# A change to a kernel

A Trainium2 kernel in raw Bass. Each change is traced through the code before it is run; then its result is given, and at the end why.

## The inputs

From the reference program:

~~~python
D_MODEL = 1024
BATCH = 1
SEQ = 256
DEPTH = 4
HEAD_DIM = 64
ROT_DIM = HEAD_DIM // 4
ROPE_THETA = 500000.0
N_MIXERS = 3
A_HEADS = D_MODEL // HEAD_DIM
A_KV_HEADS = 4
A_WINDOW = 128
WIN_BLK = 128
B_HEADS = D_MODEL // HEAD_DIM
B_GROUPS = ((128, 1), (512, 4), (2048, 16))
C_HEADS = D_MODEL // HEAD_DIM
MOBA_BLOCK = 256
MOBA_TOPK = 3
MOBA_QCHUNK = 16
D_FF = ((8 * D_MODEL + 3 * 256 - 1) // (3 * 256)) * 256
DN_ALPHA = (2 * DEPTH) ** 0.25
DN_BETA = (8 * DEPTH) ** -0.25
LN_EPS = 1e-5
NEG = -1e30
DEPTH_2 = 2
MEM_TOKENS = 256
N_BRANCH = 4
BRANCH_DIM = 512
CONV_DIM = 512
CONV_WIDTH = 3
DSA_HEADS = 8
DSA_HEAD_DIM = 64
IDX_HEADS = 8
IDX_DIM = 64
TOPK_MAX = 256
Q_BLOCK = 128
HG_HEADS = 4
HG_DK = 128
HG_DV = 128
HG_CHUNK = 64
MEM_HEADS = 4
MEM_HEAD_DIM = 128
ROT_DIM_2 = DSA_HEAD_DIM // 4
FFN_DIM = ((8 * D_MODEL // 3 + 255) // 256) * 256
EPS = 1e-6
IN_COLS = sum(SPLIT_SIZES)
_drawn_inputs = setup_inputs
def setup_inputs(seed=0):
    out = dict(first_inputs(seed))
    for name, value in second_inputs(seed + 1).items():
        if name != "x":
            out[name + "_2"] = value
    return out
def setup_inputs(seed=0):
    import zlib
    import numpy as np
    out = dict(_drawn_inputs(seed))
    spreads = {}
    factors = {'a_b_qkv': 2.876,
     'a_sinks': 5.562,
     'dsa_q_norm_2': 8.0,
     'dsa_k_norm_2': 8.0,
     'hgrn_lower_bounds_2': 4.111,
     'hgrn_out_norm_2': 5.581,
     'mem_norm_2': 8.0,
     'mem_q_norm_2': 8.0,
     'mem_k_norm_2': 8.0,
     'norm_ffn_2': 2.752}
    for name, (base, spread) in spreads.items():
        noise = np.random.default_rng([zlib.crc32(name.encode()), seed]).standard_normal(out[name].shape)
        drawn = base * np.exp(spread * noise) if base else spread * noise
        out[name] = __import__('jax').numpy.asarray(drawn.astype(out[name].dtype))
    for name, factor in factors.items():
        out[name] = (out[name] * factor).astype(out[name].dtype)
    return out
~~~

## The kernel

This version passes the check below. Parts that the changes do not touch are left out, as marked.

~~~python
from contextlib import ExitStack
import concourse.bass as bass
from concourse import mybir
import numpy as np
F32 = mybir.dt.float32
F32R = mybir.dt.float32r
I32 = mybir.dt.int32
ALU = mybir.AluOpType
ACT = mybir.ActivationFunctionType
AX = mybir.AxisListType
P = 128
SEQ, D = 256, 1024
T = SEQ // P
KC = D // P
NW = 512
# ... lines 16 to 19 left out
HD, ROT = 64, 16
# ... lines 21 to 26 left out
BY = -HD ** -0.5
# ... lines 28 to 32 left out
HG, HGD, HGC = 4, 128, 64
# ... lines 34 to 42 left out
class Steps:
    def __init__(self, eng, sem):
        self.eng, self.sem, self.n = eng, sem, 0
    def did(self, ins):
        ins.then_inc(self.sem, 1)
        self.n += 1
    def settle(self, but=0):
        self.eng.wait_ge(self.sem, self.n - but)
def build(nc, x_in, positions, ln_g, ln_b, a_w_qkv, a_b_qkv, a_sinks, a_w_o, a_b_o, b_w_qkv, b_w_o, c_w_qkv, c_w_o,
# ... lines 52 to 54 left out
    with ctx:
        def sb(name, shape, dt=F32):
            return ctx.enter_context(nc.sbuf_tensor(name, shape, dt))
        def sem(name):
            return ctx.enter_context(nc.semaphore(name))
# ... lines 60 to 68 left out
        yt_hi = sb("yt_hi", [P, 4, SEQ], F32R)
        yt_lo_at = -(-nc.sbuf_base // 32) * 32
        yt_lo = sb("yt_lo", [P, 4, SEQ], F32R)
# ... lines 72 to 98 left out
        dlo = nc.alloc_sbuf_tensor_at("dlo", [P, 2, 2, D], F32R, offset=dn_off)
        dhi_at = {(0, 0): dn_off + 16 * D, (0, 1): dn_off + 20 * D, (1, 0): dn_off + 24 * D, (1, 1): sm_at + 4 * D}
        dhi = {q: nc.alloc_sbuf_tensor_at(f"dhi{q[0]}{q[1]}", [P, D], F32R, offset=at) for q, at in dhi_at.items()}
# ... lines 102 to 104 left out
        abo = arena[:, 5120:6144]
        def blk(i, n=1024):
            return arena[:, i * 1024:i * 1024 + n]
        pflat = pts[:, :, :].rearrange("p a b -> p (a b)")
        sqr, rtmp = pflat[:, 0:1024], pflat[:, 1024:1536].rearrange("p (k c) -> p k c", k=4)
        smflat = sm[:, :, :].rearrange("p a b -> p (a b)")
        mem_gain, mix_gain = smflat[:, 0:D], pflat[:, 0:D]
        hyc = smflat[:, 0:1024].rearrange("p (t c) -> p t c", t=T)
        hid = tok[:, 0].rearrange("p t c -> p (t c)").rearrange("p (b t f) -> p b t f", b=2, t=T)
        silu_g = tok[:, 1].rearrange("p t c -> p (t c)")[:, 0:T * FN].rearrange("p (t f) -> p t f", t=T)
        relu2 = blk(7).rearrange("p (b h s) -> p b h s", b=2, h=2)
        dist = blk(0, SEQ).bitcast(I32)
        dwork = blk(1, SEQ).bitcast(I32)
        rope_pos = blk(2, 2 * T).bitcast(I32).rearrange("p (b t) -> p b t", b=2)
        freq = blk(2)[:, 16:16 + HALF]
        rwork = blk(3, 6 * 2 * T * HALF).rearrange("p (k c) -> p k c", k=6)
        CH = NCH * HG
        HSTATE = [blk(0)[:, 0:512], blk(0)[:, 512:1024], blk(2)[:, 0:512]]
        def chunked(i):
            return blk(i).rearrange("p (c s) -> p c s", s=HGC)
        def headed(i):
            return blk(i).rearrange("p (h s) -> p h s", s=SEQ)
        def tiled(i):
            return blk(i).rearrange("p (t c) -> p t c", t=T)
        banks = {n: ctx.enter_context(nc.psum_tensor(f"bank_{n}", [P, 512], F32))
                 for n in ("L0", "L1", "S0", "S1", "T0", "T1", "O0", "O1")}
        LB, SB, TB, OB = (["L0", "L1"], ["S0", "S1"], ["T0", "T1"], ["O0", "O1"])
        QB = SB + LB
        ACC = [["S0", "S1"], ["O0", "O1"]]
        raw_full = [[sem(f"raw_full{q}_{h}") for h in range(2)] for q in range(SLOTS)]
        hi_done, lo_done = sem("hi_done"), sem("lo_done")
        lin_done = sem("lin_done")
        aev, dev = sem("act_evacuated"), sem("dve_evacuated")
# ... lines 138 to 143 stand in the diff
        thi_done, tlo_done = sem("thi_done"), sem("tlo_done")
        turn_done = sem("turn_done")
        rope_done = sem("rope_done")
        s_done = sem("s_done")
        ttr_done, nb_done = sem("ttr_done"), sem("nb_done")
        p_done = sem("p_done")
        pt_done, pt_act_done, rl_done = sem("pt_done"), sem("pt_act_done"), sem("rl_done")
        pv_done, o_done = sem("pv_done"), sem("o_done")
        var_done, rstd_done = sem("var_done"), sem("rstd_done")
        x_ready = sem("x_ready")
        in_full, out_full = sem("in_full"), sem("out_full")
        loaded, late_loaded = sem("loaded"), sem("late_loaded")
        gb_full, rows_full = sem("gb_full"), sem("rows_full")
        const_done = sem("const_done")
        trig = sem("trig")
        rel_done, rel_used = sem("rel_done"), sem("rel_used")
        sel_done = sem("sel_done")
        conv_done = sem("conv_done")
        hg_act, hg_dve, hg_pe = sem("hg_act"), sem("hg_dve"), sem("hg_pe")
        dve_step, act_step, pool_step = sem("dve_step"), sem("act_step"), sem("pool_step")
        stages = []
        chunks = []
        lin_at, fin = {}, {}
        n = dict(lin=0, w=0, d=0, aev=0, dev=0, tp=0, sg=0, turn=0, rope=0, seg=0, unit=0, stat=0, ffn=0, gb=0,
                 xr=0, h=0, ttr=0, p=0, pt=0, pta=0, nb=0, rel=0, conv=0, hga=0, hgd=0, hgp=0, sel=0, inn=0)
        def add(kind, **kw):
            st = dict(kind=kind, at=dict(n), deferred=False, **kw)
            stages.append(st)
            return st
        def load_gains(rows, after):
            add("gains", rows=rows, after=after)
            n["gb"] += len(rows)
        def split(src, ready, dst, nkc=KC, inside=False):
# ... lines 177 to 180 left out
            return (tlo_done, [[st["at"]["sg"] + k // 2 + 1 for k in range(nkc)]] * T, dst)
# ... lines 182 to 187 left out
        def renorm(norm, dst, alpha, lhs=None, weights=None, bias=False):
            st = add("renorm", norm=norm, dst=dst, alpha=alpha, lhs=lhs, bias=bias, w=n["w"], gbv=n["gb"],
                     rows=x if norm == "layer" else r, second=second[0] if lhs else None,
                     when=[(x_ready, n["xr"] + t + 1) for t in range(T)])
            second[0] = None
            if lhs:
                for half in range(2):
                    chunks.append(([(0, cols(weights, half * NW, (half + 1) * NW))], KC, NW))
                for t in range(T):
                    for half in range(2):
                        finishes(n["w"] + half, t, t == T - 1)
# ... lines 199 to 207 left out
            return (tlo_done, [[st["at"]["sg"] + 2 * t + k // 4 + 1 for k in range(KC)] for t in range(T)], (xt_hi, xt_lo))
        def linear(lhs, loads, ncols, evac, nkc=KC, turned=False, func=ACT.Copy, narrow=None, after=(),
# ... lines 210 to 212 left out
            chunks.append((loads, nkc, ncols))
# ... lines 214 to 221 left out
        def pair(lhs, loads, evac, kws):
            st = add("pair", lhs=lhs, second=second[0], evac=evac, w=n["w"],
                     two=[dict(evac=evac, w=n["w"] + q, ncols=NW, turned=False, narrow=None, func=ACT.Copy, **kw)
                          for q, kw in enumerate(kws)])
            second[0] = None
            for ld in loads:
                chunks.append((ld, KC, NW))
# ... lines 229 to 249 left out
        def headnorm(buf, nh, hd, gain, after, gate=None):
# ... lines 251 to 254 left out
        def attention(units, ready, first, behind, lead=2, in_twos=False, fill=(), ps=sm, rounds=0, shared=False):
# ... lines 256 to 262 left out
            for i, u in enumerate(units):
# ... lines 264 to 267 left out
                for row, (pieces, _, _) in enumerate(u["rows"]):
                    for mask, products in pieces:
# ... lines 270 to 272 left out
                        u["pieces"].append((row, off, width, bank, used, mask, products))
# ... lines 274 to 277 left out
                u["nb"] = n["nb"] + 1 if len(u["pieces"]) > len(u["rows"]) else None
# ... lines 279 to 294 left out
        def ffn(lhs, w_up, w_dn, alpha, evacuate=False, mem=None):
# ... lines 296 to 299 left out
            for j in range(FJ):
                chunks.append((("ffn", w_up, j), KC, NW))
# ... lines 302 to 310 left out
        def rows_of(src, when):
            st = add("rows", rows=src, when=when)
# ... lines 313 to 315 left out
            return (tlo_done, [[st["at"]["sg"] + 2 * t + k // 4 + 1 for k in range(KC)] for t in range(T)], (xt_hi, xt_lo))
# ... lines 317 to 334 left out
        def head_ap(buf, h, c0, c1):
            return buf[HD * (h % 2):HD * (h % 2) + HD, h // 2, c0:c1]
# ... lines 337 to 339 left out
        for i in range(DEPTH):
            kind, j = i % 3, i // 3
            if kind == 0:
# ... lines 343 to 345 left out
                add("abias", j=j, after=[x_is if i == 0 else (down_done, n["d"])])
# ... lines 347 to 349 left out
                def heads(tk):
                    return tk.rearrange("p t (h d) -> p t h d", d=HD)
# ... lines 352 to 371 left out
                for h in range(16):
                    kv, rows = h // 4, []
                    for t in range(T):
                        m, nk = causal(1, t)
                        rows.append(([(m, [(head_ap(qT, h, t * P, t * P + P),
                                            kT[HD * (h % 2):HD * (h % 2) + HD, kv, 0:nk], nk)])],
                                     [vv[:, s, kv * HD:kv * HD + HD] for s in range(nk // P)],
                                     r[:, t, h * HD:h * HD + HD]))
                    units.append(dict(rows=rows, dv=HD, sink=(j, h)))
                o_is = attention(units, [(turn_done, n["turn"]), (dev, n["dev"])], first, behind, in_twos=True)
                wo, bias = a_w_o[j], True
            elif kind == 1:
# ... lines 384 to 386 left out
                def b_cols(which, g, half):
                    c0 = (g * 3 + which) * D + half * NW
                    return [(0, cols(b_w_qkv[j], c0, c0 + NW))]
                for half in range(2):
                    pend, todo = [], [(w, g) for g in range(3) for w in range(2)] + [(2, g) for g in range(3)]
                    if half == 0:
# ... lines 393 to 395 left out
                        q_ok = rope(dsts[0].rearrange("p t (h d) -> p t h d", d=HD), 8, 0, is_in[0])
                        pair_end()
                        k_ok = rope(dsts[1].rearrange("p t (h d) -> p t h d", d=HD), 8, 0, is_in[1])
                        turn(dsts[0], q_ok, qT[0], by=BY)
                        pend, todo = [(dsts[1], k_ok, kT[0], 4, 1.0)], todo[2:]
                    for which, g in todo:
# ... lines 402 to 405 left out
                        st = linear(lhs, b_cols(which, g, half), NW, "act", dst=dst, after=after)
                        done = (aev, n["aev"])
                        if which < 2:
                            ok = rope(dst.rearrange("p t (h d) -> p t h d", d=HD), 8, 0, done)
# ... lines 410 to 413 left out
                    for pair_ in range(4):
                        for t, h in [(t, h) for t in range(T) for h in (2 * pair_, 2 * pair_ + 1)]:
                            hh = half * 8 + h
# ... lines 417 to 420 left out
                            rows = [(pieces, [vv[g][:, s, h * HD:h * HD + HD] for g in range(3) for s in range(nk // P)],
                                     r[:, t, hh * HD:hh * HD + HD])]
                            units.append(dict(rows=rows, dv=HD, sink=None))
                    o_is = attention(units, [(aev, n["aev"])], (turn_done, n["turn"]), [st], lead=1, in_twos=True, shared=True)
                wo, bias = b_w_o[j], False
            else:
# ... lines 427 to 433 left out
                ok = rope(dsts[0].rearrange("p t (h d) -> p t h d", d=HD), 8, 0, is_in[0])
                pair_end()
                ok2 = rope(dsts[1].rearrange("p t (h d) -> p t h d", d=HD), 8, 0, is_in[1])
                turn(dsts[0], ok, qT[:, 0:4], by=BY)
                pend = [(dsts[1], ok2, qT[:, 4:8], 4, BY)]
                for c in range(2, 6):
                    which, half = c // 2, c % 2
                    dst = vv[:, :, half * NW:(half + 1) * NW] if which == 2 else next_tok()
# ... lines 442 to 444 left out
                    done = (aev, n["aev"])
                    if which < 2:
                        ok = rope(dst.rearrange("p t (h d) -> p t h d", d=HD), 8, 0, done)
                    for f in pend:
                        turn(*f)
                    pend = [(dst, ok, (qT, kT)[which][:, 4 * half:4 * half + 4], 4, (BY, 1.0)[which])] if which < 2 else []
                units = []
                for h in range(16):
                    rows = []
                    for t in range(T):
                        m, nk = causal(0, t)
                        rows.append(([(m, [(head_ap(qT, h, t * P, t * P + P), head_ap(kT, h, 0, nk), nk)])],
                                     [vv[:, s, h * HD:h * HD + HD] for s in range(nk // P)],
                                     r[:, t, h * HD:h * HD + HD]))
                    units.append(dict(rows=rows, dv=HD, sink=None))
# ... lines 460 to 480 left out
        for l in range(DEPTH2):
# ... lines 482 to 498 left out
            def gate(branch, half, dst, inside=None):
                linear(lhs, w_cols(C_GATE + branch * D + half * NW), NW, "act", dst=dst, func=ACT.Sigmoid, inside=inside,
                       after=[(dev, n["dev"]), (rope_done, n["rope"])])
                return (dst, n["aev"])
            def lift(branch, ylhs, half, held, first=False):
                gtk, gate_is = held
                linear(ylhs, [(0, cols(w_lift[l, branch], half * NW, (half + 1) * NW))], NW, "lift", nkc=4,
                       gate=gtk, gate_is=gate_is, half=half, first=first, into=(SB, OB)[half])
# ... lines 507 to 510 left out
            linear((tlo_done, [[n["sg"] - 4] * KC] * T, (xt_hi, xt_lo)), [(0, cols(mem_w_kv[l], NW, 2 * NW))], NW, "act",
# ... lines 512 to 514 left out
            i_ok = rope(heads_of(tb, HD), 8, 1, is_in[0])
# ... lines 516 to 521 left out
            headnorm(kd[:, :, 0:HD].rearrange("p t (h d) -> p t h d", d=HD), 1, HD, gains[:, l, 64:128], small_ok)
            rope(kd.rearrange("p t (h e) -> p t h e", e=128)[:, :, :, 0:HD], 2, 1, small_ok)
# ... lines 524 to 541 left out
            for h in range(4):
                units.append(dict(dv=128, sink=None, rows=[
# ... lines 544 to 547 left out
            ylhs = split(ym, o_is, (yt_hi, yt_lo), nkc=4)
# ... lines 549 to 553 left out
            headnorm(heads_of(tc, HD), 8, HD, gains[:, l, 0:64], dq_in)
            gate_1 = gate(1, 1, ta)
            q_ok = rope(heads_of(tc, HD), 8, 1, dq_in)
# ... lines 557 to 563 left out
            for h in range(8):
                rows = []
                for t in range(T):
                    nk = P * (t + 1)
                    rows.append(([(sel[:, t, 0:nk], [(head_ap(dqT, h, t * P, t * P + P),
                                                      kkT[HD * (h % 2):HD * (h % 2) + HD, 0, 0:nk], nk)])],
                                 [dvv[:, s, :] for s in range(t + 1)], yb[:, t, h * HD:h * HD + HD]))
                units.append(dict(rows=rows, dv=HD, sink=None))
            o_is = attention(units, [(aev, small_ok[1])], (turn_done, n["turn"]), [], in_twos=True, fill=fill,
                             ps=ps2)
            ylhs = split(yb, o_is, (yt_hi, yt_lo), nkc=4, inside=True)
# ... lines 575 to 585 left out
            ylhs = (conv_done, [[n["conv"]] * 4] * T, (yt_hi, yt_lo))
# ... lines 587 to 616 left out
            ylhs = split(hyc, y_ok, (yt_hi, yt_lo), nkc=4, inside=True)
# ... lines 618 to 620 left out
            add("lifts", lhs=ylhs, rows=second[0], held=(gate_0, gate_1), w=n["w"])
            for half in range(2):
                chunks.append(([(0, cols(w_lift[l, 2], half * NW, (half + 1) * NW))], 4, NW))
            for t in range(T):
                for half in range(2):
                    finishes(n["w"] + half, t, t == T - 1)
# ... lines 627 to 636 left out
        for w, (loads, _, _) in enumerate(chunks):
            count[w % SLOTS] += 16 * (2 if loads[0] == "ffn" else len(loads))
            full.append(count[w % SLOTS])
# ... lines 640 to 643 left out
        def filled(fill, i, steps):
            per, total = T * KC, T * KC * len(fill)
            a, b = total * i // steps, total * (i + 1) // steps
            return [(st, max(a - q * per, 0), min(b - q * per, per)) for q, st in enumerate(fill)
# ... lines 648 to 650 left out
        def split_at(fill, i, steps):
            for q, st in enumerate(fill):
# ... lines 653 to 663 left out
        def _(sp):
            for t_, pos in enumerate((positions, positions_2)):
# ... lines 666 to 669 left out
            def load(w):
# ... lines 671 to 673 left out
                for h in range(2):
                    ks = slice(h * nkc // 2, (h + 1) * nkc // 2)
# ... lines 676 to 691 left out
            for st in stages:
# ... lines 693 to 698 left out
                elif st["kind"] == "ffn":
                    w0, d0 = st["w"], st["d"]
                    wd = st["wd"].rearrange("(j k p) n -> p (j k) n", k=2, p=P)
                    def down(j):
                        d = d0 + j
                        if d >= 2:
                            sp.wait_ge(down_done, d - 1)
                        sp.dma_start(draw[:, d % 2, :, :], wd[:, 2 * j:2 * j + 2, :]).then_inc(draw_full[d % 2], 16)
# ... lines 707 to 709 left out
                    down(0)
                    down(1)
                    load_upto(w0 + 3)
                    for j in range(1, FJ - 2):
                        load_upto(w0 + j + 3)
                        down(j + 1)
                    down(FJ - 1)
# ... lines 717 to 722 left out
        def _(pool):
# ... lines 724 to 744 left out
            for st in stages:
                if st["kind"] == "gains":
# ... lines 747 to 749 left out
                    for k, row in enumerate(st["rows"]):
                        pool.dma_start(gb[:, k, :], row.partition_broadcast(P)).then_inc(gb_full, 16)
                elif st["kind"] == "late_loads":
                    for l in range(DEPTH2):
                        for k, (g, o, w) in enumerate(((dsa_q_norm, 0, 64), (dsa_k_norm, 64, 64), (hg_out_norm, 128, 128),
# ... lines 755 to 797 left out
        def _(act):
            step = Steps(act, act_step)
            splitting = [0]
            def split_hi(w, halves=(0, 1)):
# ... lines 802 to 806 left out
                for h in halves:
                    ks = slice(h * nkc // 2, (h + 1) * nkc // 2)
# ... lines 809 to 826 left out
            def evacuated(st, t, bank):
# ... lines 828 to 832 left out
                elif st["narrow"]:
                    kd, dvv = st["narrow"]
                    step.did(act.activation(kd[:, t, 0:HD], ps[:, 0:HD], ACT.Copy))
                    step.did(act.activation(dvv[:, t, :], ps[:, 64:128], ACT.Copy))
                    step.did(act.activation(kd[:, t, 128:128 + HD], ps[:, 128:192], ACT.Copy))
# ... lines 838 to 844 left out
            for st in stages:
# ... lines 846 to 872 left out
                elif st["kind"] == "lifts":
                    split_upto(st["w"] + 2)
                    rows_hi(st["rows"], 0)
                elif st["kind"] == "ahead":
                    split_upto(st["w"])
                elif st["kind"] == "pair":
                    a, b = st["two"]
# ... lines 880 to 889 left out
                elif st["kind"] == "pair_end":
                    if st["of"]["evac"] == "act":
                        evacuated(st["of"]["two"][1], 1, LB[1])
# ... lines 893 to 908 left out
                elif st["kind"] == "attention":
                    U = st["units"]
                    def exps(i):
# ... lines 912 to 916 left out
                        for row in range(len(u["rows"])):
                            mine = [q for q in u["pieces"] if q[0] == row]
                            q = slice(mine[0][1], mine[-1][1] + mine[-1][2])
                            if u["sink"]:
                                q = slice(q.start - (row == 0), q.stop + (row > 0))
# ... lines 922 to 924 left out
                    def copies(i):
                        u, k = U[i], at["unit"] + i
                        for q, (c0, c1) in enumerate(u["turns"]):
# ... lines 928 to 933 left out
                    def evacuate(i):
# ... lines 935 to 937 left out
                        for row, (_, _, o) in enumerate(u["rows"]):
# ... lines 939 to 957 left out
                elif st["kind"] == "ffn":
                    w0, d0 = st["w"], st["d"]
                    then, mem_split = st["then"], st["mem_split"]
                    def hi_down(j):
                        d = d0 + j
                        act.wait_ge(draw_full[d % 2], 16 * (d // 2 + 1))
                        if d >= 2:
                            act.wait_ge(down_done, d - 1)
                        for k in range(2):
                            act.activation(dhi[d % 2, k][:, :], draw[:, d % 2, k, :], ACT.Copy).then_inc(dhi_done, 1)
# ... lines 968 to 971 left out
                    def hidden_hi(j, t=None):
                        q = at["tp"] + j + (t == 1)
                        ts = slice(0, SEQ) if t is None else slice(t * P, (t + 1) * P)
                        act.wait_ge(tp_done, q + 1)
                        act.activation(yt_hi[:, 2 * (j % 2):2 * (j % 2) + 2, ts], turned_rows(q, t), ACT.Copy) \
# ... lines 977 to 1009 left out
                elif st["kind"] == "select":
# ... lines 1011 to 1013 left out
                    for e in range(4 * T):
# ... lines 1015 to 1019 left out
                        act.activation(relu2[:, k % 2, :, 0:nk],
                                       banks[SB[(at["seg"] + e) % 2]][:, :].rearrange("p (h s) -> p h s", s=SEQ)[:, :, 0:nk],
                                       ACT.Relu, scale=HD ** -0.5).then_inc(rel_done, 1)
# ... lines 1023 to 1068 left out
        def _(dve):
            step = Steps(dve, dve_step)
            splitting = [0]
            def split_lo(w, halves=(0, 1)):
# ... lines 1073 to 1075 left out
                for h in halves:
                    ks = slice(h * nkc // 2, (h + 1) * nkc // 2)
# ... lines 1078 to 1084 left out
            def rows_lo(st, t):
                for g in range(2):
                    q = st["at"]["tp"] + 2 * t + g
                    dst = (slice(None), slice(4 * g, 4 * g + 4), slice(t * P, (t + 1) * P))
                    dve.wait_ge(thi_done, st["at"]["sg"] + 2 * t + g + 1)
                    dve.tensor_tensor(xt_lo[dst], banks[TB[q % 2]][:, :].rearrange("p (k s) -> p k s", s=P),
                                      xt_hi[dst].bitcast(F32), ALU.subtract).then_inc(tlo_done, 1)
            def group_lo(st, g):
                hi, lo = st["dst"]
                dve.wait_ge(thi_done, st["at"]["sg"] + g + 1)
                dve.tensor_tensor(lo[:, 2 * g:2 * g + 2, :],
                                  banks[TB[(st["at"]["tp"] + g) % 2]][:, :].rearrange("p (k s) -> p k s", s=SEQ),
                                  hi[:, 2 * g:2 * g + 2, :].bitcast(F32), ALU.subtract).then_inc(tlo_done, 1)
            def add_residual(st, t, h):
                dst, cs = st["dst"], slice(h * NW, (h + 1) * NW)
# ... lines 1100 to 1102 left out
                else:
                    ps = banks[ACC[t][h]]
# ... lines 1105 to 1151 left out
            def biased(st, t, bank):
# ... lines 1153 to 1158 left out
                kd = st["tk"][:, t, :].rearrange("p (h e d) -> p h e d", e=2, d=HD)
                for e in range(2):
                    step.did(dve.tensor_tensor(kd[:, :, e, :], ps[:, 0:256].rearrange("p (h d) -> p h d", d=HD),
                                               abias[:, c0:c0 + 256].rearrange("p (h d) -> p h d", d=HD), ALU.add))
# ... lines 1163 to 1172 left out
            def lifted(w, t, half, bank, held, first=False):
                gate, gate_is = held
                h0 = half * NW
# ... lines 1176 to 1183 left out
            for st in stages:
# ... lines 1185 to 1228 left out
                elif st["kind"] == "masks":
# ... lines 1230 to 1232 left out
                    for g, dil in enumerate(DILATIONS[1:]):
# ... lines 1234 to 1250 left out
                elif st["kind"] == "linear":
# ... lines 1252 to 1257 left out
                    for t in range(T):
                        if st["evac"] == "bias":
                            biased(st, t, LB[t])
                        elif st["evac"] == "lift":
                            lifted(st["w"], t, st["half"], st["into"][t], (st["gate"], st["gate_is"]), st["first"])
                elif st["kind"] == "lifts":
# ... lines 1264 to 1266 left out
                    for half in range(2):
                        lifted(w + half, 0, half, (SB, OB)[half][0], st["held"][half])
                    split_lo(w + 2, (1,))
                    lifted(w, 1, 0, SB[1], st["held"][0])
                    rows_lo(st["rows"], 0)
# ... lines 1272 to 1274 left out
                elif st["kind"] == "pair":
                    a, b = st["two"]
# ... lines 1277 to 1292 left out
                elif st["kind"] == "pair_end":
                    if st["of"]["evac"] == "bias":
                        biased(st["of"]["two"][1], 1, LB[1])
                elif st["kind"] == "renorm":
# ... lines 1297 to 1315 left out
                    else:
                        dve.wait_ge(down_done, at["d"])
# ... lines 1318 to 1327 left out
                elif st["kind"] == "rope":
# ... lines 1329 to 1335 left out
                    for q, (a, b) in enumerate(((x1, cs), (x2, sn), (x2, cs), (x1, sn))):
# ... lines 1337 to 1340 left out
                elif st["kind"] == "dup":
                    dve.wait_ge(rope_done, at["rope"])
                    dve.tensor_copy(st["buf"][:, :, :, HD:2 * HD], st["buf"][:, :, :, 0:HD]).then_inc(rope_done, 1)
# ... lines 1344 to 1396 left out
                elif st["kind"] == "attention":
                    U = st["units"]
                    if at["sel"]:
                        dve.wait_ge(sel_done, at["sel"])
                    def maxima(i):
                        u, k = U[i], at["unit"] + i
                        count = len(u["rows"])
# ... lines 1404 to 1408 left out
                        for q, (row, off, width, bank, b0, m, products) in enumerate(u["pieces"]):
# ... lines 1410 to 1421 left out
                    def copies(i):
# ... lines 1423 to 1425 left out
                        for q, (c0, c1) in enumerate(u["turns"]):
# ... lines 1427 to 1431 left out
                    def reciprocal(i):
                        u, k = U[i], at["unit"] + i
                        count = len(u["rows"])
# ... lines 1435 to 1447 left out
                elif st["kind"] == "ffn":
                    w0, d0 = st["w"], st["d"]
                    then, mem_split = st["then"], st["mem_split"]
                    def lo_down(j):
                        d = d0 + j
                        for k in range(2):
                            dve.wait_ge(dhi_done, 2 * d + k + 1)
                            dve.tensor_tensor(dlo[:, d % 2, k, :], draw[:, d % 2, k, :], dhi[d % 2, k][:, :].bitcast(F32),
                                              ALU.subtract).then_inc(dlo_done, 1)
# ... lines 1457 to 1461 left out
                    def hidden_lo(j, t=None):
                        q = j + (t == 1)
                        ts = slice(0, SEQ) if t is None else slice(t * P, (t + 1) * P)
                        dst = (slice(None), slice(2 * (j % 2), 2 * (j % 2) + 2), ts)
                        dve.wait_ge(thi_done, at["sg"] + q + 1)
                        dve.tensor_tensor(yt_lo[dst], turned_rows(at["tp"] + q, t), yt_hi[dst].bitcast(F32), ALU.subtract) \
                           .then_inc(tlo_done, 1)
                    def add_rows(t):
                        for h in range(2):
                            q = slice(h * NW, (h + 1) * NW)
                            dve.scalar_tensor_tensor(out=x[:, t, q], in0=x[:, t, q], scalar=st["alpha"],
                                                     in1=banks[ACC[t][h]][:, :], op0=ALU.mult, op1=ALU.add).then_inc(dev, 1)
# ... lines 1474 to 1525 left out
                    if st["evacuate"]:
                        dve.wait_ge(down_done, d0 + FJ)
# ... lines 1528 to 1544 left out
                elif st["kind"] == "conv_end":
                    dve.wait_ge(*st["after"])
                    dve.wait_ge(conv_done, at["conv"])
                    step.did(dve.tensor_copy(yt_hi[:, :, :], headed(3)))
                    step.settle()
                    dve.tensor_tensor(yt_lo[:, :, :], headed(3), yt_hi[:, :, :].bitcast(F32), ALU.subtract) \
# ... lines 1551 to 1585 left out
                elif st["kind"] == "decayed":
# ... lines 1587 to 1596 left out
                    for q, dst in enumerate((1, 3)):
# ... lines 1598 to 1602 left out
                elif st["kind"] == "hgrn":
# ... lines 1604 to 1613 left out
                    for c, bank in ((1, "O1"), (2, "S0")):
                        dve.wait_ge(hg_pe, hp + T + 1 + c)
                        dve.wait_ge(hg_dve, hd_ + k + 2 + T + c)
                        for h in range(HG):
                            q = slice(h * P, (h + 1) * P)
# ... lines 1619 to 1660 left out
        def _(pe):
# ... lines 1662 to 1665 left out
            def turn_rows(st, t):
                pe.wait_ge(*st["when"][t])
                for g in range(2):
# ... lines 1669 to 1671 left out
                    for k in range(4):
                        c0 = (4 * g + k) * P
                        mm = pe.transpose(banks[name][:, k * P:(k + 1) * P], st["rows"][:, t, c0:c0 + P], ident[:, :])
                    mm.then_inc(tp_done, 1)
                    held[name] = (tlo_done, st["at"]["sg"] + 2 * t + g + 1)
            def turn_heads(st):
                at = st["at"]
                pe.wait_ge(*st["ready"])
                for t in range(T):
                    name = TB[(at["tp"] + t) % 2]
                    take(name)
                    for b in range(st["nb"]):
                        mm = pe.transpose(banks[name][:, b * P:(b + 1) * P], st["src"][:, t, b * P:(b + 1) * P], ident[:, :])
                    mm.then_inc(tp_done, 1)
                    held[name] = (turn_done, at["turn"] + t + 1)
            def product(st, first=0, last=None):
# ... lines 1688 to 1692 left out
                for step_ in range(first, T * nkc if last is None else last):
# ... lines 1694 to 1701 left out
                    for b, kk in [divmod(2 * k, nkc), divmod(2 * k + 1, nkc)] if st["turned"] else [(0, k)]:
# ... lines 1703 to 1706 left out
                        for q, (xx, ww) in enumerate(((xh, wh), (xl, wh), (xh, wl))):
                            if st["turned"]:
                                o, c0 = slice(b * SEQ, (b + 1) * SEQ), (2 * t + b) * P
                                mm = pe.matmul(banks[name][:, o], ww[:, kk, c0:c0 + P], xx[:, kk, :],
                                               start=(kk == 0 and q == 0), stop=(kk == nkc - 1 and q == 2))
                            else:
                                mm = pe.matmul(banks[name][:, 0:st["ncols"]], xx[:, kk, t * P:(t + 1) * P], ww[:, kk, :],
                                               start=(kk == 0 and q == 0), stop=(kk == nkc - 1 and q == 2))
                    if k == nkc - 1:
                        mm.then_inc(lin_done, 1)
                        held[name] = (frees[0], frees[1] + t + 1)
            def three(bank, lhs, w, t, ks, first=False, rows=False):
                ready, values, (xh, xl) = lhs
                wh, wl = wide(whi, w, KC, NW), wide(wlo, w, KC, NW)
                for k in ks:
                    if rows and k % 2 == 0:
                        pe.wait_ge(ready, values[t][k + 1])
                    if first and k in (0, KC // 2):
                        pe.wait_ge(lo_done, 2 * w + 1 + (k > 0))
                    for q, (xx, ww) in enumerate(((xh, wh), (xl, wh), (xh, wl))):
                        mm = pe.matmul(banks[bank][:, :], xx[:, k, t * P:(t + 1) * P], ww[:, k, :],
                                       start=(k == 0 and q == 0), stop=(k == KC - 1 and q == 2))
                if ks[-1] == KC - 1:
                    mm.then_inc(lin_done, 1)
            def turn_group(st, g):
                pe.wait_ge(*st["ready"])
                name = TB[(st["at"]["tp"] + g) % 2]
                take(name)
                for k in range(2):
                    for t in range(T):
                        c0, o0 = (2 * g + k) * P, k * SEQ + t * P
                        mm = pe.transpose(banks[name][:, o0:o0 + P], st["src"][:, t, c0:c0 + P], ident[:, :])
# ... lines 1739 to 1744 stand in the diff
                    pe.wait_ge(const_done, 5 + HALF)
                elif st["kind"] == "renorm":
                    if st["lhs"]:
                        w = st["w"]
                        for t in range(T):
                            for h in range(2):
                                take(LB[h])
                                args = (LB[h], st["lhs"], w + h, t)
                                if t == 1 and h == 1:
                                    three(*args, ALL[:KC // 2])
                                    turn_rows(st, 0)
                                    three(*args, ALL[KC // 2:])
                                elif t == 0 and h == 0 and st["second"]:
                                    three(*args, ALL[:KC // 2], first=True, rows=True)
                                    turn_rows(st["second"], 1)
                                    three(*args, ALL[KC // 2:], first=True, rows=True)
                                else:
                                    three(*args, ALL, first=(t == 0), rows=(h == 0))
                                held[LB[h]] = (dev, at["dev"] + 2 * t + h + 1)
                elif st["kind"] == "lifts":
                    w = st["w"]
                    ready, values, (xh, xl) = st["lhs"]
                    for t in range(T):
                        for h in range(2):
                            name = (SB, OB)[h][t]
                            take(name)
                            wh, wl = wide(whi, w + h, 4, NW), wide(wlo, w + h, 4, NW)
                            for k in range(4):
                                if t == 0 and k % 2 == 0:
                                    pe.wait_ge(ready, values[0][k + 1])
                                    pe.wait_ge(lo_done, 2 * (w + h) + 1 + k // 2)
                                for q, (xx, ww) in enumerate(((xh, wh), (xl, wh), (xh, wl))):
                                    mm = pe.matmul(banks[name][:, :], xx[:, k, t * P:(t + 1) * P], ww[:, k, :],
                                                   start=(k == 0 and q == 0), stop=(k == 3 and q == 2))
                            mm.then_inc(lin_done, 1)
                            held[name] = (dev, at["dev"] + 2 * t + h + 1)
                            if t == 1 and h == 0:
                                turn_rows(st["rows"], 0)
                elif st["kind"] == "pair":
                    w = st["w"]
                    frees = (aev, at["aev"]) if st["evac"] == "act" else (dev, at["dev"])
                    for t in range(T):
                        for q in range(2):
# ... lines 1788 to 1793 left out
                            else:
                                three(*args, ALL, first=(t == 0), rows=(q == 0))
# ... lines 1796 to 1805 left out
                elif st["kind"] == "attention":
                    U = st["units"]
                    pe.wait_ge(*st["first"])
                    def scores(i):
                        u, was = U[i], -1
                        for q, (row, off, width, bank, b0, m, products) in enumerate(u["pieces"]):
# ... lines 1812 to 1814 left out
                            for qq, kk, nk in products:
                                mm = pe.matmul(banks[name][:, b0:b0 + nk], qq, kk, start=True, stop=True)
                                b0 += nk
                            was = bank
                            if q + 1 == len(u["pieces"]) or u["pieces"][q + 1][3] != bank:
                                mm.then_inc(s_done, 1)
                                held[name] = (ttr_done, u["ttr0"] + q + 1)
                    def scores_of_two(i):
                        two = U[i:i + 2]
                        name = lambda v, bank: st["qb"][(v["bank0"] + bank) % len(st["qb"])]
                        for v in two:
                            for bank in range(v["banks"]):
                                take(name(v, bank))
                        for q, pieces in enumerate(zip(*(v["pieces"] for v in two))):
                            for e in range(len(pieces[0][6])):
                                for v, (row, off, width, bank, b0, m, products) in zip(two, pieces):
                                    qq, kk, nk = products[e]
                                    b1 = b0 + sum(c for _, _, c in products[:e])
                                    mm = pe.matmul(banks[name(v, bank)][:, b1:b1 + nk], qq, kk, start=True, stop=True)
                                    if e + 1 == len(products) and (q + 1 == len(v["pieces"]) or v["pieces"][q + 1][3] != bank):
                                        mm.then_inc(s_done, 1)
                                        held[name(v, bank)] = (ttr_done, v["ttr0"] + q + 1)
                    def turned(i):
                        u, k = U[i], at["unit"] + i
                        pe.wait_ge(p_done, k + 1)
                        for q, (c0, c1) in enumerate(u["turns"]):
                            name = TB[(u["tp0"] + q) % 2]
                            take(name)
                            for c in range(c0, c1, P):
                                mm = pe.transpose(banks[name][:, c - c0:c - c0 + P], st["ps"][:, k % 3, c:c + P], ident[:, :])
                            mm.then_inc(tp_done, 1)
                            held[name] = (pt_act_done, u["pta0"] + sum(u["by_act"][:q + 1])) if u["by_act"][q] else \
                                (pt_done, u["pt0"] + q + 1 - sum(u["by_act"][:q + 1]))
                    def values_(i):
# ... lines 1849 to 1855 left out
                        for row, (_, vs, _) in enumerate(u["rows"]):
                            for q, v in enumerate(vs):
                                for e in range(2 if u["dv"] == HD else 1):
                                    half = slice(e * HD, (e + 1) * HD) if u["dv"] == HD else slice(0, P)
                                    mm = pe.matmul(banks[name][half, row * u["dv"]:(row + 1) * u["dv"]],
                                                   pts[:, k % 2, c * P + half.start:c * P + half.stop], v,
                                                   start=(q == 0), stop=(q == len(vs) - 1))
                                c += 1
                        mm.then_inc(pv_done, 1)
# ... lines 1865 to 1881 left out
                elif st["kind"] == "ffn":
                    w0, d0, sg0, tp0, h0 = st["w"], st["d"], at["sg"], at["tp"], at["h"]
                    then, mem_split = st["then"], st["mem_split"]
                    def up(j, t, ks=ALL):
# ... lines 1886 to 1889 left out
                        three(name, st["lhs"], w0 + j, t, ks, first=(t == 0), rows=(j == 0))
                        held[name] = (h_done, h0 + o + 1)
                    def turned_hidden(j, t=None):
# ... lines 1893 to 1896 left out
                        for k in range(2):
                            for t_ in ((0, 1) if t is None else (t,)):
                                o0 = k * SEQ + t_ * P if t is None else k * P
                                mm = pe.transpose(banks[name][:, o0:o0 + P], hid[:, j % 2, t_, k * P:(k + 1) * P], ident[:, :])
                        mm.then_inc(tp_done, 1)
                        held[name] = (tlo_done, sg0 + q + 1)
                    def down(j, t, ks=(0, 1)):
                        d, b = d0 + j, j % 2
                        pe.wait_ge(tlo_done, sg0 + j + 1 + (j == FJ - 1 and t == 1))
                        if j == 0:
                            for h in range(2):
                                take(ACC[t][h])
                        for k in ks:
                            pe.wait_ge(dlo_done, 2 * d + k + 1)
                            for h in range(2):
                                n_ = slice(h * NW, (h + 1) * NW)
                                for q, (yy, ww) in enumerate(((yt_hi, dhi[d % 2, k][:, n_]), (yt_lo, dhi[d % 2, k][:, n_]),
                                                              (yt_hi, dlo[:, d % 2, k, n_]))):
                                    mm = pe.matmul(banks[ACC[t][h]][:, :], yy[:, 2 * b + k, t * P:(t + 1) * P], ww,
                                                   start=(j == 0 and k == 0 and q == 0),
                                                   stop=(j == FJ - 1 and k == 1 and q == 2))
                        if t == 1 and ks[-1] == 1:
                            mm.then_inc(down_done, 1)
                        elif j == FJ - 1 and t == 0:
                            mm.then_inc(sum_done, 1)
                    up(0, 0)
                    if st["second"]:
                        up(1, 0, ALL[:LATE])
                        turn_rows(st["second"], 1)
                        up(1, 0, ALL[LATE:])
                    else:
                        up(1, 0)
                    up(0, 1)
                    up(1, 1, ALL[:KC // 2])
                    turned_hidden(0)
# ... lines 1932 to 1943 stand in the diff
                    turned_hidden(FJ - 1, 0)
                    up(FJ - 1, 1, ALL[:2])
                    down(FJ - 1, 0)
                    up(FJ - 1, 1, ALL[2:])
                    down(FJ - 2, 1, (0,))
                    turned_hidden(FJ - 1, 1)
                    down(FJ - 2, 1, (1,))
                    if then:
                        turn_rows(then, 0)
                    if mem_split:
                        turn_group(mem_split, 0)
                        turn_group(mem_split, 1)
                    down(FJ - 1, 1, (0,))
                    if mem_split:
                        turn_group(mem_split, 2)
                        turn_group(mem_split, 3)
                    down(FJ - 1, 1, (1,))
                    if st["evacuate"]:
                        for q in range(4):
                            held[ACC[q // 2][q % 2]] = (dev, at["dev"] + q + 1)
                    else:
                        for q in range(4):
                            held[ACC[q // 2][q % 2]] = (dev, then["at"]["dev"] + q + 1)
                elif st["kind"] == "select":
                    pe.wait_ge(*st["ready"])
                    for e in range(0, 4 * T, 2):
                        t, pair = e // 4, (e % 4) // 2
                        nk = P * (t + 1)
                        names = [SB[(at["seg"] + e + half) % 2] for half in range(2)]
                        for name in names:
                            take(name)
                        for b in range(2):
                            for half, name in enumerate(names):
                                q = slice(half * HD, (half + 1) * HD)
                                mm = pe.matmul(banks[name][:, b * SEQ:b * SEQ + nk], st["iqT"][q, 2 * pair + b, t * P:(t + 1) * P],
                                               st["kkT"][q, 1, 0:nk], start=True, stop=True)
                                if b == 1:
                                    mm.then_inc(s_done, 1)
                                    held[name] = (rel_done, at["rel"] + e + half + 1)
                        for late, a, b in filled(st["fill"], e // 2, 2 * T):
                            product(late, a, b)
                elif st["kind"] == "hgrn":
# ... lines 1986 to 1988 left out
                    for t in range(T):
                        take(SB[t])
                        for h in range(HG):
                            q = slice(t * P, (t + 1) * P)
                            mm = pe.matmul(banks[SB[t]][:, h * P:(h + 1) * P], headed(7)[:, h, q], headed(6)[:, h, q],
                                           start=True, stop=True)
                        mm.then_inc(hg_pe, 1)
                        held[SB[t]] = (hg_dve, hd_ + k + 3 + t)
                    for t in range(T):
                        name = TB[(at["tp"] + t) % 2]
                        take(name)
                        for h in range(HG):
                            mm = pe.transpose(banks[name][:, h * P:(h + 1) * P], headed(8)[:, h, t * P:(t + 1) * P],
                                              ident[:, :])
                        mm.then_inc(tp_done, 1)
# ... lines 2004 to 2007 left out
                    for c, name in enumerate(("O0", "O1", "S0")):
                        take(name)
                        rows = slice((c % 2) * HGC, (c % 2 + 1) * HGC)
                        for h in range(HG):
                            q = slice(h * P, (h + 1) * P)
                            mm = pe.matmul(banks[name][:, q], tiled(4)[rows, c // 2, q], st["hv"][rows, c // 2, q], start=True,
                                           stop=True)
                        mm.then_inc(hg_pe, 1)
# ... lines 2016 to 2018 left out
                    for t in range(T):
                        name = OB[t]
                        take(name)
                        for h in range(HG):
                            q = slice(h * P, (h + 1) * P)
# ... lines 2024 to 2027 left out
                            mm = pe.matmul(banks[name][:, q], headed(3)[:, h, t * P:(t + 1) * P], HSTATE[2 * t][:, q],
                                           start=False, stop=True)
                        mm.then_inc(hg_pe, 1)
# ... lines 2031 to 2035 left out
_OUT = ((1, SEQ, D), "float32")
def kernel(**inputs):
# ... lines 2038 to 2041 left out
    for name in _INS:
        a = np.ascontiguousarray(inputs[name])
        arrays[f"in_{name}"] = a
        args.append(nc.dram_tensor(f"in_{name}", a.shape, mybir.dt.from_np(a.dtype), kind="ExternalInput").ap())
    args.append(nc.dram_tensor("out_0", _OUT[0], mybir.dt.from_np(np.dtype(_OUT[1])), kind="ExternalOutput").ap())
    build(nc, *args)
    return _run(nc, [arrays], core_ids=[0]).results[0]["out_0"]
~~~

## The check

Each version is built for the chip and then run in the instruction-level simulator with its race detector on. The run must end, and the outputs must be finite and agree with the reference within bounds. A version can fail by a data race, a semaphore race, a deadlock, NaN or inf, wrong values, a read of memory that it has not written, or a refusal by the build. The simulator fills memory that was never written with NaN and refuses most reads of bytes that still belong to an earlier tile. The race detector takes semaphore waits and drains, with what follows from them, as order. Queue order serves between TensorE's matmuls and transposes, except in the row-tile case below; on another engine it does not order a compute instruction's write after an earlier compute instruction's read, whatever the distance. It also counts as data races, when nothing orders them, two engines on one PSUM bank and 32-partition quadrant, reads included; two matmuls from different row tiles of one tiling mode into one bank and quadrant; and two Pool instructions in which different Q7 cores both read or both write the same 16 partitions, the cores being counted from each operand's start partition. A wait on an engine's compute instruction covers its earlier compute instructions. Most reads of SBUF or PSUM bytes last written under another tensor's name are refused, padding included.

## Change 1, to the kernel above

~~~diff
--- before.py
+++ after.py
@@ -138,6 +138,7 @@
         draw_full = [sem("draw_full0"), sem("draw_full1")]
         dhi_done, dlo_done = sem("dhi_done"), sem("dlo_done")
         down_done = sem("down_done")
+        half_done = sem("half_rows_done")
         sum_done = sem("sum_done")
         silu_done, h_done = sem("silu_done"), sem("hidden_done")
         tp_done = sem("transposed")
@@ -1739,6 +1740,7 @@
                 mm.then_inc(tp_done, 1)
                 held[name] = (tlo_done, st["at"]["sg"] + g + 1)
             ALL, LATE = list(range(KC)), 6
+            in_halves = [0]
             for st in stages:
                 at = st["at"]
                 if st["kind"] == "setup":
@@ -1932,12 +1934,32 @@
                     up(1, 1, ALL[KC // 2:])
                     down(0, 0)
                     down(0, 1)
+                    def down_in_halves(j):
+                        d, b, done = d0 + j, j % 2, in_halves[0]
+                        pe.wait_ge(tlo_done, sg0 + j + 1)
+                        pe.wait_ge(dlo_done, 2 * d + 2)
+                        order = [(t, h) for t in range(T) for h in range(2)]
+                        for q in range(4):
+                            before = done + (-1, 0, 2, 4)[q]
+                            if before > 0:
+                                pe.wait_ge(half_done, before)
+                            if q == 1:
+                                pe.wait_ge(down_done, d)
+                            for k in range(2):
+                                for yy, ww in ((yt_hi, dhi[d % 2, k]), (yt_lo, dhi[d % 2, k]), (yt_hi, dlo[:, d % 2, k, :])):
+                                    two = []
+                                    for half, (t, h) in enumerate((order[q], order[(q + 2) % 4])):
+                                        rows = slice(half * HD, (half + 1) * HD)
+                                        two.append(pe.matmul(banks[ACC[t][h]][:, :], yy[rows, 2 * b + k, t * P:(t + 1) * P],
+                                                             ww[rows, h * NW:(h + 1) * NW], start=False, stop=False))
+                            two[0].then_inc(half_done, 1)
+                            two[1].then_inc(half_done if q < 3 else down_done, 1)
+                        in_halves[0] += 7
                     for j in range(2, FJ - 1):
                         up(j, 0)
                         turned_hidden(j - 1)
                         up(j, 1)
-                        down(j - 1, 0)
-                        down(j - 1, 1)
+                        down_in_halves(j - 1)
                     turned_hidden(FJ - 2)
                     up(FJ - 1, 0)
                     down(FJ - 2, 0)
~~~

### Trace

1. The diff by hunk.
   - Hunk 1: new semaphore `half_done`, named "half_rows_done".
   - Hunk 2: new Python counter `in_halves = [0]` ahead of the TensorE stage loop. It is shared by all ffn stages.
   - Hunk 3a: new function `down_in_halves(j)`. It reads `yt_hi`, `yt_lo`, `dhi`, `dlo` on partitions 0:64 and 64:128, writes ACC banks S0, S1, O0, O1, waits on `tlo_done`, `dlo_done`, `half_done`, `down_done`, and increments `half_done` and `down_done`.
   - Hunk 3b: in `for j in range(2, FJ - 1)`, the calls `down(j - 1, 0)` and `down(j - 1, 1)` become `down_in_halves(j - 1)`.

2. Hunk 1. Each call adds 7 to `half_done`. D_FF = ceil(8192/768)*256 = 11*256 = 2816, and FFN_DIM = ((2730+255)//256)*256 = 2816. With 256 columns per chunk, FJ = 11. The loop runs j = 2..9, so it makes 8 calls, for chunks 1..8, or 56 increments per ffn. Six ffn stages would give 336. The printed list of semaphores is below the 256 on the core, of which some are reserved.

3. Coverage of the product. `order` = [(0,0),(0,1),(1,0),(1,1)], with banks S0, S1, O0, O1.
   - q=0: rows 0:64 to S0, rows 64:128 to O0.
   - q=1: rows 0:64 to S1, rows 64:128 to O1.
   - q=2: rows 0:64 to O0, rows 64:128 to S0.
   - q=3: rows 0:64 to O1, rows 64:128 to S1.
   
   Each bank gets both halves once, each with k = 0, 1 and three products. The old code summed 128 rows for k = 0, 1 with the same three products. Nothing is doubled or lost; only the fp32 order of addition changes.

4. Operands. `yy[rows, 2*b+k, t*P:(t+1)*P]` is [64, 128] stationary. `ww[rows, h*NW:(h+1)*NW]` is [64, 512] moving. `dhi[d % 2, k]` is a [P, D] tensor, and `dlo[:, d % 2, k, :]` is a [P, D] view, so both take two indices. Both operands start at partition 0 or at 64, and both are F32R. The output is [128, 512] fp32, one whole bank from partition 0. The TensorE page of the Trainium skill places row tiles by the operands' start partitions at 0/32/64/96, which fits. That page gives no separate row-tile limit for F32R, so a small doubt remains there.

5. Accumulation bits. Could `start=False` meet cleared bits? `down(0, t)` runs first in each ffn, and its matmul has `start=(j == 0 and k == 0 and q == 0)`, over all 128 partitions and 512 columns of each ACC bank. By the PSUM page, that sets the bits of those columns in all four quadrants, and no printed matmul inside the loop starts a group in S0, S1, O0 or O1. The bank names of `up` are in left-out lines, but `up` already ran among these open sums, interleaved the same way. The halves therefore add, and `stop` is set by the last `down(FJ-1, ...)`.

6. Row-tile conflicts within one call, first trip: chunk 1, done = 0. Increments: q=0 gives 1 (rows 0:64) and 2 (rows 64:128); q=1 gives 3 and 4; q=2 gives 5 and 6; q=3 gives 7 and then `down_done`.
   - Inside a pair the two banks differ, and q=0 and q=1 use four different banks.
   - q=2 writes O0 with rows 0:64, which q=0 wrote with rows 64:128, and S0 the other way round. It waits for done + 2 = 2, the second increment of q=0. That covers both members of q=0.
   - q=3 reuses O1 and S1 with the tiles swapped and waits for done + 4 = 4, the end of q=1.
   
   `two` is rebuilt for every k and product, so the increments sit on the last matmul of each tile. No unordered pair is left inside a call.

7. Could `half_done >= 2` be met by the increments of q=0's first tile and q=1's first tile, since row tiles run concurrently? The TensorE page states that MATMULs are monotone in start and in end, even over tiles, and that a single increment on the last is sound. The check says that a wait on an engine's compute instruction covers its earlier compute instructions. So the value 2 means q=0's second member, and the increments come in issue order from one engine. No semaphore race follows.

8. Between calls, middle trip: chunk 2, done = 7. q=0 waits for 6, the second member of chunk 1's q=2. That covers the S0 and O0 writes, whose tiles swap. q=1 waits for 7, chunk 1's q=3 on O1, and for `down_done >= d`. With d = d0 + 2, that is `down(0, 1)` plus chunk 1's q=3 on S1. All of these were issued before, so the waits can be met. Last trip: chunk 8, done = 49: waits 48, 49, 51, 53, all issued earlier.

9. First call: q=0 has `before` = -1 and q=1 has 0, so neither waits on `half_done`. Does S0 or O0 race with the full-row `down(0, 0)` and `down(0, 1)`? The call first waits `tlo_done >= sg0 + 2`. That comes from `hidden_lo(1)`, which waits `thi_done`. `hidden_hi(1)` waits `tp_done` from `turned_hidden(1)`, issued in trip j=2 after `down(0, 1)`. A wait on that transpose covers the earlier matmuls, so the order is complete before q=0. In a second ffn stage, done = 56, and the waits for 55 and 56 are already met; the new first call is held by the same chain.

10. Return to full rows: after chunk 8, `turned_hidden(9)`, `up(10, 0)`, `down(9, 0)`. `down` waits `tlo_done >= sg0 + 10`, which descends from `turned_hidden(9)`, issued after chunk 8's last pair. Both row tiles are therefore finished before the full-row write into S0 and S1. `down(FJ-2, 1)` comes later on the same queue.

11. Waits dropped by the replacement. `down` waited `dlo_done` for 2d+1 and 2d+2 and the same `tlo_done` value. The new function waits 2d+2 at once, which covers the first. `lo_down` waits `dhi_done` for each k first, so `dhi` is ordered through it too. Could waiting for k=1 up front deadlock? `hi_down` needs only `draw_full` and `down_done >= d - 1`, met by chunk d-2, which was issued a whole trip earlier. `down_done` still rises only once per chunk, so no cycle forms. `take` was only for j = 0, and `down(0, ...)` still does it.

12. Release of buffers. `hi_down` overwrites `dhi` and SP overwrites `draw` on `down_done`. That increment is on q=3's second member, the last matmul of the chunk. It covers q=3's first member in the other row tile, by the completion order of step 7. Slot j%2 of `yt_hi` is rewritten after `tp_done` of `turned_hidden(j)`, issued after chunk j-2's halves, so all its readers are covered. `yt_lo` follows `thi_done`. `dlo` of slot d%2 is written after `dhi_done` of chunk d, hence after `down_done >= d - 1`.

13. Weighing. The riskiest new access is q=2's write of O0 and S0 from swapped row tiles, closed by `before = done + (-1, 0, 2, 4)[q]` with value done + 2. Next is q=1 of the following call on S1, closed by `pe.wait_ge(down_done, d)`. Counts, bits, coverage and releases all hold. What remains is the unstated treatment of F32R in row tiles. The forecast is that the version passes.

Verdict before the run: it passes the check (chance of passing: 87 in 100).

### Result

The version passed the check. It also gave the right result on a Trainium2 chip.

## Why change 1 passed

A near version failed with a data race:

~~~text
PsumBankConflict: PSUM bank conflict (core 0): PE WRITE(bank_O0) and the earlier PE WRITE(bank_O0) both use PSUM bank 6, partitions 0-31, and nothing orders them: the earlier instruction is PE instruction #666 and engine PE is only synchronized with PE instructions through #640. PSUM collision: two Tensor Engine matmuls from different row tiles (stationary operands at SBUF partitions 64 and 0, tiling mode 64x128) write the same PSUM bank quadrant (partitions 0-127 and 0-127) without ordering. The PE array runs different row tiles of one tiling mode concurrently; on trn2 this is NRT error 1004 (PSUM_COLLISION) at 4 or more fp32 columns per matmul and silently wrong sums at 1-2 columns.
[cut]
~~~

From that version to this one:

~~~diff
--- before.py
+++ after.py
@@ -139,4 +139,5 @@
         dhi_done, dlo_done = sem("dhi_done"), sem("dlo_done")
         down_done = sem("down_done")
+        half_done = sem("half_rows_done")
         sum_done = sem("sum_done")
         silu_done, h_done = sem("silu_done"), sem("hidden_done")
@@ -1740,4 +1741,5 @@
                 held[name] = (tlo_done, st["at"]["sg"] + g + 1)
             ALL, LATE = list(range(KC)), 6
+            in_halves = [0]
             for st in stages:
                 at = st["at"]
@@ -1934,16 +1936,24 @@
                     down(0, 1)
                     def down_in_halves(j):
-                        d, b = d0 + j, j % 2
+                        d, b, done = d0 + j, j % 2, in_halves[0]
                         pe.wait_ge(tlo_done, sg0 + j + 1)
+                        pe.wait_ge(dlo_done, 2 * d + 2)
                         order = [(t, h) for t in range(T) for h in range(2)]
-                        for k in range(2):
-                            pe.wait_ge(dlo_done, 2 * d + k + 1)
-                            for yy, ww in ((yt_hi, dhi[d % 2, k]), (yt_lo, dhi[d % 2, k]), (yt_hi, dlo[:, d % 2, k, :])):
-                                for q in range(4):
+                        for q in range(4):
+                            before = done + (-1, 0, 2, 4)[q]
+                            if before > 0:
+                                pe.wait_ge(half_done, before)
+                            if q == 1:
+                                pe.wait_ge(down_done, d)
+                            for k in range(2):
+                                for yy, ww in ((yt_hi, dhi[d % 2, k]), (yt_lo, dhi[d % 2, k]), (yt_hi, dlo[:, d % 2, k, :])):
+                                    two = []
                                     for half, (t, h) in enumerate((order[q], order[(q + 2) % 4])):
                                         rows = slice(half * HD, (half + 1) * HD)
-                                        mm = pe.matmul(banks[ACC[t][h]][:, :], yy[rows, 2 * b + k, t * P:(t + 1) * P],
-                                                       ww[rows, h * NW:(h + 1) * NW], start=False, stop=False)
-                        mm.then_inc(down_done, 1)
+                                        two.append(pe.matmul(banks[ACC[t][h]][:, :], yy[rows, 2 * b + k, t * P:(t + 1) * P],
+                                                             ww[rows, h * NW:(h + 1) * NW], start=False, stop=False))
+                            two[0].then_inc(half_done, 1)
+                            two[1].then_inc(half_done if q < 3 else down_done, 1)
+                        in_halves[0] += 7
                     for j in range(2, FJ - 1):
                         up(j, 0)
~~~

The likeliest break is q=2. In q=0, rows 0:64 write S0 and rows 64:128 write O0. In q=2 the two row tiles swap those banks. Queue order does not serve across row tiles, as the message and the check state; the PSUM page gives the same chip hazard.

`pe.wait_ge(half_done, before)` with `before` = done + 2 holds q=2 until q=0's second member has finished. With done + 4 it holds q=3, which swaps S1 and O1, until q=1 has finished. The loop order matters too. q is now outermost, so each tile adds all six products, two k by three, into one bank before the swap.

The near version ran q innermost and had no such wait: the swap came within every (k, product) pass, and again between passes. Its message names two writes of bank_O0, from stationary operands at partitions 64 and 0. That is likely q=0's second member against q=2's first. PE was synchronized only through #640, while the earlier write was #666.

Between calls a second guard exists in both versions. `pe.wait_ge(tlo_done, sg0 + j + 1)` descends from `turned_hidden(j)`, issued after the previous chunk's halves. The waits for done - 1, for done + 0 and on `down_done` at q=1 therefore repeat an order already present.

The trace in hindsight. Step 6 decided it: it found the swap of O0 and S0 between q=0 and q=2 and closed it with the value 2, then S1 and O1 with 4. Step 9 found the `tlo_done` chain for the first call. The same chain also covers the crossing in step 8, which the trace closed by the semaphore counts alone; those counts hold as well. The open doubt in step 4, F32R operands in row tiles, is settled by the simulator pass and the correct chip run. Step 5 rested on left-out lines for the bank names of `up`, and said so. No chip run of the near version is shown.

To carry over. When matmuls are split into row tiles that exchange PSUM banks, list for each bank which tile wrote it last, and check that a completion wait or an explicit drain, not queue order, stands before the other tile's first write. Finishing each tile's accumulation before the exchange leaves fewer such crossings to guard.
